# A change to a kernel

A Trainium2 kernel in Tile. Each change is traced through the code before it is run; then its result is given, and at the end why.

## The inputs

From the reference program:

~~~python
D_MODEL = 2048
BATCH = 1
SEQ = 256
DEPTH = 1
D_MIX = D_MODEL
HEAD_DIM = 64
NSA_HEADS = 16
NSA_KV_GROUPS = 2
NSA_REP = NSA_HEADS // NSA_KV_GROUPS
NSA_WIDTH = NSA_HEADS * HEAD_DIM
KV_WIDTH = NSA_KV_GROUPS * HEAD_DIM
CMP_BLOCK = 32
CMP_STRIDE = 16
CMP_HIDDEN = 256
SEL_BLOCK = 64
SEL_TOPK = 16
WINDOW = 512
Q_BLOCK = 128
FORCED_SCORE = 1.0e4
SSM_WIDTH = D_MIX - NSA_WIDTH
SSM_HEADDIM = 64
SSM_HEADS = SSM_WIDTH // SSM_HEADDIM
SSM_GROUPS = 4
SSM_REP = SSM_HEADS // SSM_GROUPS
SSM_STATE = 128
CONV_WIDTH = 4
CHUNK = 256
XBC_WIDTH = SSM_WIDTH + 2 * SSM_GROUPS * SSM_STATE
ROPE_THETA = 500000.0
ROT_DIM = HEAD_DIM // 4
N_EXPERT_GROUPS = 4
EXPERTS_PER_GROUP = 8
N_EXPERTS = N_EXPERT_GROUPS * EXPERTS_PER_GROUP
EXPERT_TOPK = 2
D_EXPERT = 512
MOE_BLOCK = 128
DEEPNORM_ALPHA = (2 * DEPTH) ** 0.25
DEEPNORM_BETA = (8 * DEPTH) ** -0.25
NORM_EPS = 1e-5
PROJ_WIDTHS = (NSA_WIDTH, 6 * KV_WIDTH, 3 * NSA_HEADS, SSM_WIDTH, XBC_WIDTH, SSM_HEADS)
~~~

The reference program's inputs, by name, type and shape:

~~~text
x: float32 [1, 256, 2048]
positions: int32 [1, 256]
w_in: float32 [1, 2048, 4928]
cmp_k_pe: float32 [1, 32, 64]
cmp_k_w1: float32 [1, 2048, 256]
cmp_k_b1: float32 [1, 256]
cmp_k_w2: float32 [1, 256, 64]
cmp_v_pe: float32 [1, 32, 64]
cmp_v_w1: float32 [1, 2048, 256]
cmp_v_b1: float32 [1, 256]
cmp_v_w2: float32 [1, 256, 64]
conv_w: float32 [1, 4, 1, 2048]
conv_b: float32 [1, 2048]
dt_bias: float32 [1, 16]
a_log: float32 [1, 16]
d_skip: float32 [1, 16]
ssm_norm_w: float32 [1, 1024]
w_out: float32 [1, 2048, 2048]
ln1_g: float32 [1, 2048]
ln1_b: float32 [1, 2048]
w_router_group: float32 [1, 2048, 4]
b_router_group: float32 [1, 4]
w_router_expert: float32 [1, 2048, 32]
b_router_expert: float32 [1, 32]
w_gate: float32 [1, 32, 2048, 512]
w_up: float32 [1, 32, 2048, 512]
w_down: float32 [1, 32, 512, 2048]
ln2_g: float32 [1, 2048]
ln2_b: float32 [1, 2048]
~~~

## The kernel

This version passes the check below. Parts that the changes do not touch are left out, as marked.

~~~python
import math
from contextlib import ExitStack
import numpy as np
import concourse.bass as bass
import concourse.tile as tile
from concourse import mybir
from concourse._compat import with_exitstack
F32 = mybir.dt.float32
F32R = mybir.dt.float32r
BF16 = mybir.dt.bfloat16
I32 = mybir.dt.int32
AF = mybir.ActivationFunctionType
OP = mybir.AluOpType
X = mybir.AxisListType.X
PSUM = bass.MemoryType.PSUM
P = 128
T = 256
D = 2048
KT = D // P
NEG = -1.0e30
ALPHA = 2.0 ** 0.25
EPS = 1e-5
TINY = float(np.finfo(np.float32).tiny)
INV_FREQ = (np.float32(500000.0) ** (-np.arange(0, 16, 2, dtype=np.float32) / np.float32(16))).astype(np.float32)
TWO_PI_1 = 6.28125
TWO_PI_2 = float(np.float32(2 * math.pi - 6.28125))
TWO_PI_3 = float(np.float32(2 * math.pi - 6.28125 - float(np.float32(2 * math.pi - 6.28125))))
MAGIC = 12582912.0
NE = 32
CAP = 64
FE = 512
NBLK = 7
RAW = (0, 1, 2, 3)
SPLIT = ((4, 5), (6, 7), (8, 9))
XT_HI, XT_LO = (10, 11), (12, 13)
QS = (14, 15)
KS = 16
YN_HI, YN_LO = 17, 18
XBC = (19, 20)
XTOK = (19, 20)
EARLY, CMP = 16, 19
CW1 = ((14, 15), (17, 18))
KHL, QHL = 20, (17, 20)
DXS, U2, ZS = 14, 15, 16
YS_HI, YS_LO = 10, 11
ACC = (12, 13)
HP = (10, 11)
RT = 19
XGS = 19
RING = (20, 14, 16, 15, 21, 22, 23, 17, 18, 0, 1, 2, 3, 8, 9, 4, 5, 6, 7) + ACC
WORK = 23
CHUNKS = ["a", "kv", "q0", "q1", "x0", "x1", "x2", "x3", "z0", "z1"]
COLUMNS = [("conv_w", 64), ("conv_b", 16), ("ssm_norm_w", 8), ("cmp_k_b1", 2), ("cmp_v_b1", 2),
           ("cmp_k_pe", 16), ("cmp_v_pe", 16), ("ln1_g", 16), ("ln1_b", 16)]
def bcast_rows(ap, n=P):
    return bass.AP(tensor=ap.tensor, offset=ap.offset, ap=[[0, n]] + [list(d) for d in ap.ap])
@with_exitstack
def block_kernel(ctx: ExitStack, tc: tile.TileContext, I: dict, out: bass.AP):
    nc = tc.nc
    pe, dve, act, pool = nc.tensor, nc.vector, nc.scalar, nc.gpsimd
    consts = ctx.enter_context(tc.tile_pool(name="consts", bufs=1))
    big = ctx.enter_context(tc.tile_pool(name="big", bufs=1))
    ps = ctx.enter_context(tc.tile_pool(name="ps", bufs=1, space=PSUM))
    ctx.enter_context(tc.manual_schedule())
    BANKS = {"acc": 3, "s": 2, "t": 2, "o": 1}
    def bank(tag, name, dt=F32):
        return ps.tile([P, 512], dt, name=name, tag=tag, bufs=BANKS[tag])
    extra = {}
    def slot(i, name, dt=F32):
        if i > 20:
            return extra[0].tile([P, 2048], dt, name=name, tag=f"s{i}")
        return big.tile([P, 2048], dt, name=name, tag=f"s{i}")
    def f(ap):
        return ap.bitcast(F32)
    x_raw = [slot(XTOK[h], f"xraw{h}") for h in range(2)]
    def load_x(c):
        nc.sync.dma_start(x_raw[c // 2][:, 1024 * (c % 2):1024 * (c % 2) + 1024], I["x_t"][c])
    early = slot(EARLY, "early")
    ident = consts.tile([P, P], F32, name="ident")
    dve.memset(ident, 1.0)
    pool.affine_select(ident, ident, pattern=[[1, P]], compare_op=OP.is_equal, fill=0.0, base=0,
                       channel_multiplier=-1)
    fctx = ExitStack()
    fr = fctx.enter_context(tc.tile_pool(name="front", bufs=1))
    wk = fctx.enter_context(tc.tile_pool(name="fwork", bufs=2))
    pos_i = fr.tile([P, 2], I32, name="pos_i")
    nc.scalar.dma_start(pos_i, I["positions"][0].rearrange("(a p) -> p a", p=P))
    posc_i = fr.tile([16, 1], I32, name="posc_i")
    dve.memset(posc_i, 0)
    pa = I["positions"]
    nc.scalar.dma_start(posc_i[0:15, :], bass.AP(tensor=pa.tensor, offset=pa.offset + 31, ap=[[16, 15], [1, 1]]))
    heads = fr.tile([P, 48], F32, name="heads")
    dtb, nega, dsk = [heads[:, 16 * j:16 * j + 16] for j in range(3)]
    columns = fr.tile([P, 284], F32, name="columns")
    pcol, cw2v = columns[:, :156], columns[:, 156:].rearrange("p (k c) -> p k c", k=2)
    off, at = {}, 0
    for n, r in COLUMNS:
        off[n] = at
        at += r
    def load_small():
        nc.scalar.dma_start(heads, bcast_rows(I["heads"]))
        nc.scalar.dma_start(columns, I["columns"])
    def load_small2():
        nc.sync.dma_start(ln1.rearrange("p j k -> p (j k)"), I["ln1_pk"])
    identb = fr.tile([P, P], BF16, name="identb")
    identr = fr.tile([P, P], F32R, name="identr")
    maskb = fr.tile([P, P], BF16, name="maskb")
    dve.memset(maskb, 0.0)
    pool.affine_select(maskb, maskb, pattern=[[-1, P]], compare_op=OP.is_ge, fill=NEG, base=0,
                       channel_multiplier=1)
    sel = early[:, 1568:1696].rearrange("p (j c) -> p j c", j=2)
    dve.memset(sel, 1.0)
    for j in range(2):
        pool.affine_select(sel[:, j], sel[:, j], pattern=[[-2, 64]], compare_op=OP.is_equal, fill=0.0, base=-j,
                           channel_multiplier=1)
    tri = fr.tile([P, T], F32, name="tri")
    dve.memset(tri, 1.0)
    pool.affine_select(tri, tri, pattern=[[1, T]], compare_op=OP.is_ge, fill=0.0, base=0,
                       channel_multiplier=-1)
    cm01 = fr.tile([P, 2, 16], F32, name="cm01")
    dve.memset(cm01, 1.0)
    pool.affine_select(cm01, cm01, pattern=[[P, 2], [-16, 16]], compare_op=OP.is_ge, fill=0.0, base=-31,
                       channel_multiplier=1)
    blockm = fr.tile([P, 8], F32, name="blockm")
    dve.memset(blockm, 1.0)
    pool.affine_select(blockm, blockm, pattern=[[-16, 8]], compare_op=OP.is_ge, fill=0.0, base=0,
                       channel_multiplier=1)
    pool.affine_select(blockm, blockm, pattern=[[16, 8]], compare_op=OP.is_ge, fill=0.0, base=15,
                       channel_multiplier=-1)
    oh2 = early[:64, 1408:1440].rearrange("p (j c) -> p j c", j=2)
    dve.memset(oh2, 1.0)
    for j in range(2):
        pool.affine_select(oh2[:, j], oh2[:, j], pattern=[[-1, 16]], compare_op=OP.is_equal, fill=0.0, base=-32 * j,
                           channel_multiplier=1)
    psel2 = early[:, 1280:1408].rearrange("p (j v c) -> p j v c", j=2, v=2)
    dve.memset(psel2, 1.0)
    for j in range(2):
        pool.affine_select(psel2[:, j], psel2[:, j], pattern=[[-64, 2], [-1, 32]], compare_op=OP.is_equal, fill=0.0,
                           base=-32 * j, channel_multiplier=1)
    psel = early[:, 1696:1760].rearrange("p (v c) -> p v c", v=2)
    dve.tensor_add(psel, psel2[:, 0], psel2[:, 1])
    ones = consts.tile([P, P], F32, name="ones")
    dve.memset(ones, 1.0)
    onesb = consts.tile([P, P], BF16, name="onesb")
    dve.memset(onesb, 1.0)
    strictb = consts.tile([P, P], BF16, name="strictb")
    dve.memset(strictb, 1.0)
    pool.affine_select(strictb, strictb, pattern=[[1, P]], compare_op=OP.is_gt, fill=0.0, base=0,
                       channel_multiplier=-1)
    epsc = consts.tile([P, 1], F32, name="epsc")
    dve.memset(epsc, EPS)
    slots = consts.tile([P, P], F32, name="slots")
    pool.iota(slots, pattern=[[1, P]], base=1, channel_multiplier=0, allow_small_or_imprecise_dtypes=True)
    desc = consts.tile([P, NE], F32, name="desc")
    pool.iota(desc, pattern=[[-1, NE]], base=NE, channel_multiplier=0, allow_small_or_imprecise_dtypes=True)
    bi = consts.tile([P, 8], F32, name="bi")
    pool.iota(bi, pattern=[[1, 8]], base=0, channel_multiplier=0, allow_small_or_imprecise_dtypes=True)
    ln1 = consts.tile([P, 2, KT], F32, name="ln1")
    dve.tensor_copy(identb, ident)
    dve.tensor_copy(identr, ident)
    cmneg = fr.tile([P, 2, 16], F32, name="cmneg")
    dve.tensor_scalar(cmneg, cm01, -1.0, -NEG, op0=OP.add, op1=OP.mult)
    ohr = fr.tile([64, 16], F32R, name="ohr")
    dve.tensor_add(ohr, oh2[:, 0], oh2[:, 1])
    pieces = [(n, 320 if n == "a" else 512, k4) for n in CHUNKS for k4 in range(4)]
    pieces += [(f"o{h}{c}", 512, 2 * h + k4) for h in range(2) for c in range(4) for k4 in range(2)]
    NP = len(pieces)
    raws, splits = {}, {}
    def load(i):
        if i >= NP:
            return
        n, w, k4 = pieces[i]
        t = slot(RAW[i % 4], f"raw{i}")[:, :4 * w]
        nc.sync.dma_start(t, I["w_a"][i] if n == "a" else I["w_dense"][i - 4])
        raws[i] = t.rearrange("p (k c) -> p k c", k=4)
    def split(i, half=None):
        if i >= NP:
            return
        n, w, k4 = pieces[i]
        if half != 1:
            hi = slot(SPLIT[i % 3][0], "w_hi", F32R).rearrange("p (k c) -> p k c", k=4)
            lo = slot(SPLIT[i % 3][1], "w_lo", F32R).rearrange("p (k c) -> p k c", k=4)
            splits[i] = hi, lo
        hi, lo = splits[i]
        for eng, ks in ((dve, slice(0, 2)), (pool if i > 3 else dve, slice(2, 4)))[0 if half is None else half:None if half is None else half + 1]:
# ... lines 186 to 195 left out
    def split_x(c):
        raw = x_raw[c // 2].rearrange("p (k t) -> p k t", t=T)
        for j in range(2):
            k = slice(4 * (c % 2) + 2 * j, 4 * (c % 2) + 2 * j + 2)
            hi = xh[c // 2][:, k]
            act.copy(hi, raw[:, k])
            dve.tensor_tensor(xl[c // 2][:, k], raw[:, k], f(hi), op=OP.subtract)
    cw1 = []
    def load_cw1(j):
        kv, h = j // 2, j % 2
        if h == 0:
            cw1.append([])
        t = slot(CW1[kv][h], "cw1")
        nc.sync.dma_start(t, I["cmp_w1"][j])
        cw1[kv].append(t.rearrange("p (k c) -> p k c", c=256))
    cs = fr.tile([P, 2, 2, 8], F32, name="cs")
    csc = fr.tile([16, 1, 2, 8], F32, name="csc")
    def rope_table(tab, pos, n, cols, name):
        pf = fr.tile([n, cols, 1], F32, name=name + "_pf")
        dve.tensor_copy(pf[:, :, 0], pos)
        ang = wk.tile([n, cols, 2, 8], F32, name=name + "_ang", tag="qrt")
        for j in range(8):
            dve.tensor_scalar(ang[:, :, :, j], pf.to_broadcast([n, cols, 2]), float(INV_FREQ[j]), None, op0=OP.mult)
        k = wk.tile([n, cols, 2, 8], F32, name=name + "_k", tag="qrs")
# ... lines 220 to 230 left out
    def rope(dst, src, cos, sin, tmp):
        x1, x2 = src[..., 0:8], src[..., 8:16]
        dve.tensor_mul(tmp[..., 0:8], x2, sin)
        dve.tensor_mul(tmp[..., 8:16], x1, sin)
        dve.tensor_mul(dst[..., 0:8], x1, cos)
        dve.tensor_mul(dst[..., 8:16], x2, cos)
        dve.tensor_sub(dst[..., 0:8], dst[..., 0:8], tmp[..., 0:8])
        dve.tensor_add(dst[..., 8:16], dst[..., 8:16], tmp[..., 8:16])
    pacc = {}
    yh, yl = {}, {}
    def xk(tl, kt):
        return tl[kt // 8][:, kt % 8]
    def mm(i):
# ... lines 244 to 251 left out
        if n[0] in "xz":
            for j in range(4):
# ... lines 254 to 257 left out
                for k in range(4):
                    kt = 4 * k4 + k
                    pe.matmul(dst, hi[:, k, s], xk(xh, kt), start=(first and k == 0 and j % 2 == 0), stop=False,
                              skip_group_check=True)
                    pe.matmul(dst, hi[:, k, s], xk(xl, kt), start=False, stop=False, skip_group_check=True)
                    pe.matmul(dst, lo[:, k, s], xk(xh, kt), start=False, stop=(last and k == 3),
                              skip_group_check=True)
        else:
# ... lines 266 to 268 left out
            for c, a in [(c, a) for c in cuts for a in range(2)]:
# ... lines 270 to 273 left out
                for k in range(4):
# ... lines 275 to 278 left out
                    else:
                        th, tl = xk(xh, kt)[:, s], xk(xl, kt)[:, s]
                    pe.matmul(dst, th, hi[:, k, c], start=(first and k == 0), stop=False, skip_group_check=True)
                    pe.matmul(dst, tl, hi[:, k, c], start=False, stop=False, skip_group_check=True)
                    pe.matmul(dst, th, lo[:, k, c], start=False, stop=(last and k == 3), skip_group_check=True)
                if i == NP - 1:
                    final_sums(c, a, pb[a][:, c])
        if last and i < NP - 1:
            evac(n, 1, pacc.pop(n)[1])
    def half_done(i, n, last):
        split(i + 2, 1)
        if last and i < NP - 1:
            evac(n, 0, pacc[n][0])
        for fn, args in mid.get(i, []):
            fn(*args)
    cmp_ = {}
    gates = fr.tile([P, 2, 16, 3], F32, name="gates")
    dt = fr.tile([P, 2, 16], F32, name="dt")
    v_sb = fr.tile([P, 2, 2, P], F32, name="v_sb")
# ... lines 298 to 300 left out
    acc = {}
    stats = consts.tile([P, 2, 8, 6], F32, name="stats")
    def conv(q4, b, p):
        cw0, cb0 = off["conv_w"], off["conv_b"]
        col = lambda r, ct: pcol[:, r + ct:r + ct + 1]
        cts = [4 * q4 + 2 * b + j for j in range(2)]
        src = [p[:, j * T:(j + 1) * T] for j in range(2)]
        dst = [xbc[q4 // 2][:, ct % 8] for ct in cts]
        for j in range(2):
            act.activation(dst[j], src[j], AF.Identity, scale=col(cw0 + 48, cts[j]), bias=col(cb0, cts[j]))
        for s in (1, 2, 3):
            for j in range(2):
                dve.scalar_tensor_tensor(dst[j][:, s:], src[j][:, :T - s], col(cw0 + 16 * (3 - s), cts[j]),
                                         dst[j][:, s:], op0=OP.mult, op1=OP.add)
    def evac_q(n, a, pq):
        p = pq.rearrange("p (h d) -> p h d", d=64)
        if a == 0:
            qhl[n] = slot(QHL[int(n[1])], "qhl", F32R).rearrange("p (a h u d) -> p a h u d", a=2, h=8, u=2)
        qr = wk.tile([P, 8, 64], F32, name="qr", tag="w2")
        act.activation(qr, p, AF.Copy, scale=0.125)
        tmp = wk.tile([P, 8, 16], F32, name="qrt")
        src = wk.tile([P, 8, 16], F32, name="qrs")
        dve.tensor_scalar(src, p[:, :, 0:16], 0.125, None, op0=OP.mult)
        rope(qr, src, cs[:, a, 0:1, :].to_broadcast([P, 8, 8]), cs[:, a, 1:2, :].to_broadcast([P, 8, 8]), tmp)
        qrs[n, a] = qr
    def split_q(n, a):
        qr, qh = qrs.pop((n, a)), qhl[n][:, a]
        act.copy(qh[:, :, 0], qr)
        dve.tensor_tensor(qh[:, :, 1], qr, f(qh[:, :, 0]), op=OP.subtract)
    def evac(n, a, pb):
# ... lines 331 to 337 left out
        elif n == "kv":
# ... lines 339 to 342 left out
            kr = wk.tile([P, 2, 2, 64], F32, name="kr", tag="w2")
            act.copy(kr, pk)
            dve.tensor_copy(v_sb[:, a], p[:, :, 1, :])
            tmp = wk.tile([P, 2, 2, 16], F32, name="krt", tag="qrt")
# ... lines 347 to 374 left out
    def final_sums(cut, a, p):
        h = cut.start // 256
        v = acc[a][:, 1536 + cut.start:1536 + cut.stop]
        dve.tensor_add(v, v, p)
        if h == 1 and a == 0:
            for b in range(2):
                sums_t(3, b, (0, 1))
        dve.bn_stats(stats[:, a, 6 + h], v)
    dta = fr.tile([P, 2, 16], F32, name="dta")
    nacs = fr.tile([P, 2, 16], F32, name="nacs")
    acr = fr.tile([64, T], F32R, name="acr")
    def gates_dt():
# ... lines 387 to 390 left out
        dneg = fr.tile([P, 2, 16], F32, name="dneg")
# ... lines 392 to 401 left out
    def decay_sums():
        p = bank("t", "p_acs")
        pa_ = p[:, :32].rearrange("p (a h) -> p a h", a=2)
        pe.matmul(pa_[:, 0], tri[:, :P], dta[:, 0], start=True, stop=True)
        pe.matmul(pa_[:, 1], ones, dta[:, 0], start=True, stop=False)
        pe.matmul(pa_[:, 1], tri[:, :P], dta[:, 1], start=False, stop=True)
        dve.tensor_copy(nacs, pa_)
        pat = bank("t", "p_act")[:16, :T]
        pe.matmul(pat, dta[:, 0], tri, start=True, stop=False)
        pe.matmul(pat[:, P:], dta[:, 1], tri[:, :P], start=False, stop=True)
        zero = wk.tile([64, T], F32, name="zero", tag="w1")
        dve.memset(zero, 0.0)
# ... lines 414 to 417 left out
    kcr = fr.tile([P, 2, 2, 16], F32R, name="kcr")
# ... lines 419 to 436 left out
    def cmp_hidden():
        ph = bank("t", "p_hid")[:, :256]
        for i in range(8):
            for kv in range(2):
                for j in range(2):
                    q = 32 * (2 * kv + j)
                    pe.matmul(ph[q:q + 32], kb[kv][:, 2 * i + j].rearrange("p g c -> p (g c)"),
                              cw1[kv][i // 4][:, (2 * i + j) % 8], start=(i == 0), stop=(i == 7),
                              skip_group_check=True)
        hs = wk.tile([P, 256], F32, name="hs", tag="w1")
        act.copy(hs, ph)
        cmp_[1] = hs
    def cmp_gelu():
# ... lines 450 to 454 left out
        for kv in range(2):
            b0 = off["cmp_k_b1" if kv == 0 else "cmp_v_b1"]
            ht = fr.tile([P, 2, 2, 16], F32, name=f"hidT{kv}")
# ... lines 458 to 462 left out
    def cmp_keys():
# ... lines 464 to 470 left out
        tmpc = fr.tile([16, 2, 16], F32, name="kct")
# ... lines 472 to 475 left out
    def cmp_keys_t():
        kc2 = cmp_[2]
        pkt = bank("t", "p_kct")[:, :32].rearrange("p (g c) -> p g c", g=2)
        for g in range(2):
            pe.transpose(pkt[:, g], kc2[:, g].rearrange("p u d -> p (u d)"), ident[:16, :16])
        dve.tensor_copy(kcr[:, :, 0], pkt)
        dve.tensor_tensor(kcr[:, :, 1], pkt, f(kcr[:, :, 0]), op=OP.subtract)
    vcb, pcT = {}, {}
    def cmp_values_rep(g):
        vcb["rep"] = wk.tile([P, 2, 8, 16], F32, name="rep", tag="w1")
        dve.tensor_copy(vcb["rep"], hidT[1][:, :, g, None, :].to_broadcast([P, 2, 8, 16]))
    def cmp_values(g):
        rep = vcb.pop("rep")
        vcb[g] = fr.tile([P, 8, 64], F32, name=f"vcb{g}")
        pvc = bank("t", "p_vc")[:, :64]
        for m in range(2):
            pe.matmul(pvc, rep[:, m].rearrange("p r c -> p (r c)"), cw2v[:, m], start=(m == 0), stop=(m == 1))
        dve.tensor_tensor(vcb[g], pvc[:, None, :].to_broadcast([P, 8, 64]),
                          blockm[:, :, None].to_broadcast([P, 8, 64]), op=OP.mult)
    ks_ = {}
    qs = {}
    def keys_t(a):
        if a == 0:
            ks_[0] = slot(KS, "kst", F32R).rearrange("p (h y g t) -> p h y g t", h=2, y=2, g=2)
        for h in range(2):
            pt = bank("t", "p_kt", F32R)
            for j in range(4):
                pe.transpose(pt[:, j * P:(j + 1) * P], khl[0][:, a, h, j].rearrange("p u d -> p (u d)"), identr)
            (act.copy if h else dve.tensor_copy)(
                ks_[0][:, h, :, :, a * P:(a + 1) * P], f(pt).rearrange("p (y g t) -> p y g t", y=2, g=2))
    def queries_t(half, a):
        if a == 0:
            qs[half] = slot(QS[half], f"qs{half}", F32R).rearrange("p (h t) -> p h t", t=T)
        for j in range(2):
            pt = bank("t", "p_qt", F32R)
            for h in range(4):
                pe.transpose(pt[:, h * P:(h + 1) * P], qhl[f"q{half}"][:, a, 4 * j + h].rearrange("p u d -> p (u d)"),
                             identr)
            (act.copy if j else dve.tensor_copy)(
                qs[half][:, 4 * j:4 * j + 4, a * P:(a + 1) * P], f(pt).rearrange("p (h t) -> p h t", h=4))
    def cmp_scores(g):
        for a in range(2):
            psc = bank("t", "p_sc")[:, :256].rearrange("p (h u c) -> p h u c", h=8, u=2)
            for h in range(8):
                pe.matmul(psc[:, h], qs[g][:, h, a * P:(a + 1) * P], kcr[:, g].rearrange("p u c -> p (u c)"),
                          start=True, stop=True)
            sc = wk.tile([P, 8, 16], F32, name="sc")
            dve.tensor_tensor(sc, psc[:, :, 0], cmneg[:, a, None, :].to_broadcast([P, 8, 16]), op=OP.add)
            dve.tensor_tensor(sc, sc, psc[:, :, 1], op=OP.add)
            scs[g, a] = sc
    def cmp_softmax(g, a):
        sc = scs[g, a]
        mx = wk.tile([P, 8], F32, name="scm")
# ... lines 529 to 532 left out
        sm = wk.tile([P, 8], F32, name="scs")
# ... lines 534 to 539 left out
    def cmp_probs_t(g):
        pt = bank("t", "p_pct")
        for a in range(2):
            pe.transpose(pt[:, a * P:(a + 1) * P], scs[g, a].rearrange("p h c -> p (h c)"), ident)
        pcT[g] = fr.tile([P, T], F32, name="pcT")
        act.copy(pcT[g], pt[:, :T])
    PR, PT = {}, {}
    def scores(h):
        g, hh = h // 8, h % 8
        pr = wk.tile([P, 2, 2, T], F32, name="pr")
        nm = wk.tile([P, 2, 2], F32, name="nm")
        sm = wk.tile([P, 2, 2], F32, name="sm")
        for a in (1, 0):
            nk = P * (a + 1)
            pS = bank("s", "p_s").rearrange("p (y t) -> p y t", y=2)
            for u in range(2):
                pe.matmul(pS[:, :, :nk], qs[g][:, hh, a * P:(a + 1) * P], ks_[0][:, u, :, g, :nk], start=(u == 0),
                          stop=False)
            pe.matmul(pS[:, :, nk - P:nk], identb, maskb[:, None, :].to_broadcast([P, 2, P]), start=False, stop=True)
            dve.reduce_max(nm[:, a], pS[:, :, :nk], axis=X, negate=True)
            for y in range(2):
# ... lines 561 to 569 left out
    def probs_t(h):
        pr = PR.pop(h)
        PT[h] = wk.tile([P, 2, 384], F32, name="pT")
        for y in range(2):
            pt = bank("t", "p_pt")[:, :384]
            pe.transpose(pt[:, 0:P], pr[:, 0, y, 0:P], ident)
            pe.transpose(pt[:, P:2 * P], pr[:, 1, y, 0:P], ident)
            pe.transpose(pt[:, 2 * P:3 * P], pr[:, 1, y, P:2 * P], ident)
            (act.copy if y else dve.tensor_copy)(PT[h][:, y], pt)
    def heads_out(hp):
# ... lines 580 to 584 left out
        for y in range(2):
            for u in range(2):
                pe.matmul(po[64 * u:64 * u + 64, :], v_sb[:, 0, y, 64 * g:64 * g + 64], PT[2 * hp + u][:, y, 0:256],
                          start=(y == 0), stop=False, skip_group_check=True)
            for u in range(2):
                pe.matmul(po[64 * u:64 * u + 64, P:], v_sb[:, 1, y, 64 * g:64 * g + 64],
                          PT[2 * hp + u][:, y, 256:384], start=False, stop=False, skip_group_check=True)
        pe.matmul(po, vcb[g][:, 2 * hq:2 * hq + 2].rearrange("p h d -> p (h d)"), pcT[g], start=False, stop=True,
                  skip_group_check=True)
        act.copy(yh["0"][:, hp], po)
        dve.tensor_tensor(yl["0"][:, hp], po, f(yh["0"][:, hp]), op=OP.subtract)
    ssm = {}
    def xbc_silu(h):
        v = xbc[h].rearrange("p c t -> p (c t)")
        act.activation(v, v, AF.Silu)
    def xs_t(j, a):
        if j == 0 and a == 0:
            ssm["dxs"] = slot(DXS, "dxs").rearrange("p (a h d) -> p a h d", a=2, d=64)
        pt = bank("t", "p_xs")
        for i in range(4):
            pe.transpose(pt[:, i * P:(i + 1) * P], xbc[0][:, 4 * j + i, a * P:(a + 1) * P], ident)
        dve.tensor_tensor(ssm["dxs"][:, a, 8 * j:8 * j + 8], pt.rearrange("p (h d) -> p h d", d=64),
                          dt[:, a, 8 * j:8 * j + 8, None].to_broadcast([P, 8, 64]), op=OP.mult)
    def decays(i):
        g = i // 2
        if i % 2 == 0:
# ... lines 611 to 613 left out
            cbm = wk.tile([P, 384], F32, name="cbm", tag="pT")
# ... lines 615 to 621 left out
        dc = wk.tile([P, 2, 384], F32, name="dc", tag="pr")
# ... lines 623 to 630 left out
    def heads_y(i):
# ... lines 632 to 634 left out
        py = bank("o", "p_y")[:, :T]
        for u in range(2):
            pe.matmul(py[64 * u:64 * u + 64, :], dxs[:, 0, 2 * i + u], dc[:, u, :T], start=True, stop=False,
                      skip_group_check=True)
        for u in range(2):
            pe.matmul(py[64 * u:64 * u + 64, P:], dxs[:, 1, 2 * i + u], dc[:, u, T:], start=False, stop=True,
                      skip_group_check=True)
        for u in range(2):
# ... lines 643 to 645 left out
    def z_silu(h):
        z = zs_[0][:, 4 * h:4 * h + 4].rearrange("p c t -> p (c t)")
        act.activation(z, z, AF.Silu)
    def gate_z(g):
        u = ssm["u2"][:, 2 * g:2 * g + 2]
        dve.tensor_mul(u, u, zs_[0][:, 2 * g:2 * g + 2])
    def norm_squares(g):
        u2 = ssm["u2"]
        if g == 0:
            yh["1"] = slot(YS_HI, "ys_hi", F32R).rearrange("p (c t) -> p c t", t=T)
            yl["1"] = slot(YS_LO, "ys_lo", F32R).rearrange("p (c t) -> p c t", t=T)
        ssm["sq", g] = wk.tile([P, 2, T], F32, name="sq", tag="w2")
        act.activation(ssm["sq", g], u2[:, 2 * g:2 * g + 2], AF.Square)
    def norm_var(g):
        sq = ssm.pop(("sq", g))
        pv = bank("t", "p_var")[:, :T]
        for n in range(2):
            pe.matmul(pv, ones, sq[:, n], start=(n == 0), stop=(n == 1))
        rs = wk.tile([P, T], F32, name="rs", tag="w1")
        act.activation(rs, pv, AF.Sqrt, scale=1.0 / 256.0, bias=epsc)
        ssm["rs", g] = rs
    def group_norm(g):
        u2 = ssm["u2"]
        rs = ssm.pop(("rs", g))
        dve.reciprocal(rs, rs)
        nw0 = off["ssm_norm_w"]
        for i in (2 * g, 2 * g + 1):
            dve.scalar_tensor_tensor(u2[:, i], u2[:, i], pcol[:, nw0 + i:nw0 + i + 1], rs, op0=OP.mult, op1=OP.mult)
    def norm_split(g):
        s = slice(2 * g, 2 * g + 2)
        act.copy(yh["1"][:, s], ssm["u2"][:, s])
        dve.tensor_tensor(yl["1"][:, s], ssm["u2"][:, s], f(yh["1"][:, s]), op=OP.subtract)
    def reload_x():
        for a in range(2):
            acc[a] = slot(ACC[a], f"acc{a}")
            nc.sync.dma_start(acc[a], I["x"][a * P:(a + 1) * P])
    rt = {}
    def load_router():
        t = slot(RT, "rt")
        rt["w"] = t[:, :576].rearrange("p (k c) -> p k c", c=36)
        rt["lts"] = t[:, 1744:2000]
        rt["at"] = [t[:, 576 + 512 * j:1088 + 512 * j].rearrange("p (k t) -> p k t", k=4) for j in range(2)]
        rt["bw"] = t[:, 1976:2048].rearrange("p (v c) -> p v c", v=2)
        rt["cw"] = t[:, 1672:1744].rearrange("p (v c) -> p v c", v=2)
        rt["b"] = t[:, 1600:1636]
        rt["sel"] = t[:, 1636:1672]
        nc.sync.dma_start(t[:, :576], I["w_router"])
        nc.sync.dma_start(rt["b"], bcast_rows(I["b_router"]))
    def router_weights():
        tmp = wk.tile([P, KT, 36], F32, name="rtt", tag="pr")
        dve.tensor_add(rt["sel"], ident[:, 0:36], ident[:, 64:100])
        pool.tensor_tensor(tmp, rt["w"], pcol[:, 140:156, None].to_broadcast([P, KT, 36]), op=OP.mult)
        dve.tensor_reduce(rt["bw"][:, 1], tmp.rearrange("p k c -> p c k"), axis=X, op=OP.add)
        pool.tensor_tensor(rt["w"], rt["w"], pcol[:, 124:140, None].to_broadcast([P, KT, 36]), op=OP.mult)
        dve.tensor_reduce(rt["bw"][:, 0], rt["w"].rearrange("p k c -> p c k"), axis=X, op=OP.add)
    def router_sums():
        pw = bank("t", "p_rw")[:, :72]
        pe.matmul(pw, ones, rt["bw"].rearrange("p v c -> p (v c)"), start=True, stop=True)
        dve.tensor_scalar(rt["cw"][:, 0], pw[:, :36], -1.0, None, op0=OP.mult)
        dve.tensor_tensor(rt["cw"][:, 1], pw[:, 36:], rt["b"], op=OP.add)
    def sums_t(c, a, ks=(0, 1, 2, 3)):
        pt = bank("t", "p_at")
        for k in ks:
            pe.transpose(pt[:, k * P:(k + 1) * P], acc[a][:, c * 512 + k * P:c * 512 + (k + 1) * P], ident)
        s = slice(ks[0], ks[-1] + 1)
        act.copy(rt["at"][a][:, s], pt.rearrange("p (k t) -> p k t", k=4)[:, s])
    def router(c, a, ks):
        for k in ks:
            pe.matmul(rt["lg"][:, a], rt["at"][a][:, k], rt["w"][:, 4 * c + k], start=False, stop=(k == 3),
                      skip_group_check=True)
    def router_t(c):
        if c == 0:
            rt["lt"] = bank("s", "p_lt")[:, :T]
        for k2, a, u in [(k2, a, u) for k2 in (0, 2) for a in range(2) for u in range(2)]:
            k = k2 + u
            pe.matmul(rt["lt"][64 * u:64 * u + 36, a * P:(a + 1) * P], rt["w"][:, 4 * c + k], rt["at"][a][:, k],
                      start=(c == 0 and k < 2 and a == 0), stop=(c == 2 and k > 1), skip_group_check=True)
    def router_back():
        lt = rt["lts"]
        dve.memset(lt, 0.0)
        for u in range(2):
            r = slice(64 * u, 64 * u + 36)
            (act.copy if u else dve.tensor_copy)(lt[r], rt["lt"][r])
    def router_sum():
        rt["lg"] = bank("s", "p_lg")[:, :72].rearrange("p (a c) -> p a c", a=2)
        for a in range(2):
            pe.matmul(rt["lg"][:, a], rt["lts"][:, a * P:(a + 1) * P], rt["sel"], start=(a == 0), stop=False,
                      skip_group_check=True)
    fill, mid = {}, {}
    def at_mid(i, fn, *args):
        mid.setdefault(i, []).append((fn, args))
    def at_piece(i, fn, *args):
        fill.setdefault(i, []).append((fn, args))
    at_mid(0, split_x, 2)
    at_mid(1, split_x, 3)
    at_piece(2, rope_table, cs, pos_i, P, 2, "cs")
    at_piece(3, rope_table, csc, posc_i, 16, 1, "csc")
    at_piece(4, cmp_blocks, 0)
    at_piece(5, cmp_blocks, 1)
    at_piece(5, gates_dt)
    for j in range(4):
        at_piece(3 + j, load_cw1, j)
    at_piece(7, load_small2)
    at_mid(8, decay_sums)
    at_mid(10, cmp_hidden)
    at_piece(10, cmp_gelu)
    at_piece(11, keys_t, 0)
    at_piece(11, cmp_values_rep, 0)
    at_mid(12, cmp_keys)
    at_mid(12, cmp_values, 0)
    at_mid(12, cmp_values_rep, 1)
    at_piece(12, keys_t, 1)
    at_piece(11, split_q, "q0", 0)
    at_mid(12, split_q, "q0", 1)
    at_piece(12, queries_t, 0, 0)
    at_mid(14, cmp_keys_t)
    at_mid(14, cmp_values, 1)
    at_piece(13, queries_t, 0, 1)
    at_mid(15, cmp_scores, 0)
    at_piece(15, split_q, "q1", 0)
    at_mid(16, split_q, "q1", 1)
    at_mid(16, cmp_softmax, 0, 0)
    at_mid(17, cmp_softmax, 0, 1)
    at_mid(18, cmp_probs_t, 0)
    at_mid(19, queries_t, 1, 0)
    at_mid(20, queries_t, 1, 1)
    at_mid(21, cmp_scores, 1)
    at_mid(22, cmp_softmax, 1, 0)
    at_mid(23, cmp_softmax, 1, 1)
    for h in range(16):
        at_piece(16 + h, probs_t, h)
        if h % 2:
            at_piece(17 + h, heads_out, h // 2)
    at_mid(25, cmp_probs_t, 1)
    for h in range(16):
        at_piece(14 + h, scores, h)
    at_mid(25, xbc_silu, 0)
    at_mid(32, xbc_silu, 1)
    for j in range(2):
        for a in range(2):
            at_mid((28, 29, 30, 32)[2 * j + a], xs_t, j, a)
    for i in range(8):
        at_piece(34 + i, decays, i)
        at_piece(36 + i, heads_y, i)
    at_piece(39, reload_x)
    at_mid(37, z_silu, 0)
    at_mid(41, z_silu, 1)
    for g in range(4):
        at_piece((39, 40, 42, 43)[g], gate_z, g)
        at_piece(41 + g, norm_squares, g)
        at_mid(43 + g, norm_var, g)
        at_piece(43 + g, group_norm, g)
        at_mid(45 + g if g < 3 else 47, norm_split, g)
    at_piece(44, load_router)
    at_piece(46, router_weights)
    at_mid(48, router_sums)
    for c in range(3):
        for a in range(2):
            at_mid(50 + 2 * c, sums_t, c, a)
        at_piece(50 + 2 * c, router_t, c)
    at_piece(54, router_back)
    at_mid(55, router_sum)
    wgate, wup, wdown, wdown_last = I["w_gate"], I["w_up"], I["w_down"], I["w_down_last"]
    LASTP = NE // 2 - 1
    DOWN = [(c, 512 * c, 512) for c in range(4)]
    DOWN_LAST = [(c // 2, 256 * c, 256) for c in range(8)]
    GU = [(k, 4) for k in range(0, KT, 4)], [(k, 2) for k in range(0, KT, 2)]
    items = []
    for pr in range(NE // 2):
        gu = [(nm, src, 2 * pr + u, q) for nm, src in (("g", wgate), ("u", wup)) for q in GU[pr == LASTP] for u in range(2)]
        dn = [("d", wdown, 2 * pr + u, (lo, w)) for c, lo, w in (DOWN_LAST if pr == LASTP else DOWN) for u in range(2)]
        items += gu[:14] + dn[:5] + gu[14:] + dn[5:] if pr == 0 else gu + dn
        if pr == LASTP - 2:
            items.append(("row", None, -1, None))
    ring = {"next": 0, "tiles": {}, "free": list(RING)}
    def second(i):
        return items[i][2] == 2 * LASTP + 1
    def ring_load(n=1):
        for i in range(ring["next"], min(ring["next"] + n, len(items))):
            nm, src, e, q = items[i]
            if second(i):
                at, t = ring["open"]
            else:
                at = ring["free"].pop(0)
                t = slot(at, "w" + nm)
                ring["open"] = at, t
            ring["next"] = i + 1
            ring["tiles"][nm, e, q] = t, at
            if nm == "row":
                nc.sync.dma_start(t[:8, :512], I["ln2_rows"])
                continue
            if e // 2 == LASTP:
                t = t[:, 1024 * (e % 2):1024 * (e % 2) + 1024]
            if nm == "d":
                lo, w = q
                nc.sync.dma_start(t, src[e, lo // 512] if w == 512 else wdown_last[e - 2 * LASTP, lo // w])
                t = t.rearrange("p (f d) -> p f d", f=4)
            else:
                nc.sync.dma_start(t, src[e, q[0] // 4][:, q[0] % 4 * FE:(q[0] % 4 + q[1]) * FE])
                t = t.rearrange("p (k f) -> p k f", f=FE)
            ring["tiles"][nm, e, q] = t, at
    def ring_take(*key):
        t, at = ring["tiles"].pop(key)
        shared = any(o == at for _, o in ring["tiles"].values())
        if at not in ACC and at != WORK and not shared:
            ring["free"].append(at)
        return t
    def ring_fill():
        while ring["next"] < len(items) and (ring["free"] or second(ring["next"])):
            ring_load()
    split_x(0)
    split(0)
    load_small()
    split_x(1)
    split(1)
    for i in range(NP):
        split(i + 2, 0)
        mm(i)
        for fn, args in fill.get(i, []):
            fn(*args)
        if i == 44:
            ring_load(3)
        if i == 48:
            fctx.close()
            extra[0] = ctx.enter_context(tc.tile_pool(name="extra", bufs=1))
            mo = ctx.enter_context(tc.tile_pool(name="moe", bufs=1))
            mw = ctx.enter_context(tc.tile_pool(name="mwork", bufs=1))
            gb1 = mo.tile([8, 512], F32, name="gb1", tag="gb1")
            nc.sync.dma_start(gb1, I["ln1_rows"])
            descf = mo.tile([P, NE], F32, name="descf")
            dve.tensor_scalar(descf, desc, 1.0 / 64.0, None, op0=OP.mult)
            ring_load(6)
    ring_load(len(RING) - 11)
    hpm = {a: slot(HP[a], f"hp{a}").rearrange("p (k q) -> p k q", q=P) for a in range(2)}
    def norm_stats(st, name):
        mv = mo.tile([P, 2, 2], F32, name="mv" + name)
        for a in range(2):
            dve.bn_aggr(mv[:, a], st[:, a])
        rstd = mo.tile([P, 2], F32, name="rstd" + name)
        act.activation(rstd, mv[:, :, 1], AF.Sqrt, bias=epsc)
        dve.reciprocal(rstd, rstd)
        nmr = mo.tile([P, 2], F32, name="nmr" + name)
        return mv[:, :, 0], rstd, nmr
    lg = mo.tile([P, 2, 36], F32, name="lg")
    sums_t(3, 0, (2, 3))
    router(3, 0, (0, 1))
    sums_t(3, 1, (2, 3))
    router(3, 1, (0, 1))
    mean, rstd, nmr = norm_stats(stats, "1")
    alid = mo.tile([8, 8], F32, name="alid")
    dve.tensor_scalar(alid, ident[:8, :8], ALPHA, None, op0=OP.mult)
    for a in range(2):
        router(3, a, (2, 3))
    hv = [hpm[a].rearrange("p k q -> p q k") for a in range(2)]
    av = [acc[a].rearrange("p (q k) -> p q k", k=KT) for a in range(2)]
    for a in range(2):
        dve.scalar_tensor_tensor(lg[:, a], rt["cw"][:, 0], mean[:, a:a + 1], rt["lg"][:, a], op0=OP.mult, op1=OP.add)
    for a in range(2):
        dve.scalar_tensor_tensor(lg[:, a], lg[:, a], rstd[:, a:a + 1], rt["cw"][:, 1], op0=OP.mult, op1=OP.add)
    dve.scalar_tensor_tensor(nmr, mean, -1.0, rstd, op0=OP.mult, op1=OP.mult)
    for c in range(4):
        for a in range(2):
            act.activation(hv[a][:, :, 4 * c:4 * c + 4], av[a][:, :, 4 * c:4 * c + 4], AF.Identity,
                           scale=rstd[:, a:a + 1], bias=nmr[:, a:a + 1])
    RES = {}
    def res_rows(j, tag="acc"):
        RES[j] = bank(tag, "p_row")
        pe.matmul(RES[j], alid[:, j:j + 1].to_broadcast([8, P]), gb1, start=True, stop=True)
    FIRST = (0, 1)
    for j in FIRST:
        res_rows(j)
    def residual(j, a):
        c = j % 4
        v = acc[a][:, 512 * c:512 * c + 512]
        if j < 4:
            t = v if c in FIRST else bank("acc", "p_rt")
            dve.tensor_tensor(t.rearrange("p (q k) -> p q k", k=KT), hv[a][:, 32 * c:32 * c + 32],
                              RES[j].rearrange("p (q k) -> p q k", k=KT), op=OP.mult)
            if c not in FIRST:
                dve.tensor_add(v, v, t)
        else:
            dve.tensor_tensor(v, v, RES[j], op=OP.add)
    def small_t(name, shape, dt_=F32):
        return mo.tile([P] + list(shape), dt_, name=name)
    mg = small_t("mg", [2])
    dve.reduce_max(mg, lg[:, :, 0:4], axis=X)
    key4 = small_t("key4", [2, 4])
    for a in range(2):
        dve.scalar_tensor_tensor(key4[:, a], lg[:, a, 0:4], mg[:, a:a + 1], desc[:, :4], op0=OP.is_equal, op1=OP.mult)
    kg = small_t("kg", [2])
    dve.reduce_max(kg, key4, axis=X)
    dve.tensor_tensor(key4, key4, kg[:, :, None].to_broadcast([P, 2, 4]), op=OP.not_equal)
    el = small_t("el", [2, NE])
    for a in range(2):
        dve.scalar_tensor_tensor(el[:, a].rearrange("p (g e) -> p g e", g=4), key4[:, a, :, None].to_broadcast([P, 4, 8]),
                                 NEG, lg[:, a, 4:36].rearrange("p (g e) -> p g e", g=4), op0=OP.mult, op1=OP.add)
    top = small_t("top", [2, 8])
    key = small_t("key", [2, NE])
    topk = small_t("topk", [2, 8])
    Mb = small_t("Mb", [2, NE], BF16)
    for a in range(2):
        dve.max(top[:, a], el[:, a])
    for a in range(2):
        dve.scalar_tensor_tensor(key[:, a], el[:, a], top[:, a, 1:2], descf, op0=OP.is_ge, op1=OP.mult)
    for a in range(2):
        dve.scalar_tensor_tensor(key[:, a], el[:, a], top[:, a, 1:2], key[:, a], op0=OP.is_gt, op1=OP.add)
    for a in range(2):
# ... lines 953 to 956 left out
    pe.matmul(prk[:, 0], strictb, Mb[:, 0], start=True, stop=True)
    pe.matmul(prk[:, 1], onesb, Mb[:, 0], start=True, stop=False)
    pe.matmul(prk[:, 1], strictb, Mb[:, 1], start=False, stop=True)
    pe.matmul(prk[:, 2], onesb, Mb[:, 0], start=True, stop=False)
    pe.matmul(prk[:, 2], onesb, Mb[:, 1], start=False, stop=True)
    R = small_t("R", [2, NE])
    dve.scalar_tensor_tensor(R, prk[:, 0:2], 1.0, Mb, op0=OP.add, op1=OP.mult)
    SEL, SW = {}, {}
    def one_hots(pr):
        S = mw.tile([P, 2, P], F32, name="S", bufs=2)
        dve.tensor_tensor(S.rearrange("p a (u s) -> p a u s", u=2), slots[:, None, None, :CAP].to_broadcast([P, 2, 2, CAP]),
                          R[:, :, 2 * pr:2 * pr + 2, None].to_broadcast([P, 2, 2, CAP]), op=OP.is_equal)
        SEL[pr] = S
    def gather(dst, S, c, tags=("t",)):
        pgs = [bank(t, "p_g") for t in tags]
        at = lambda k: pgs[k * len(tags) // 4][:, k * P:(k + 1) * P]
        for k in range(4):
            for a in range(2):
                pe.matmul(at(k), hpm[a][:, 4 * c + k], S[:, a], start=(a == 0), stop=(a == 1))
        for k in range(4):
            kk = 4 * c + k
            if c % 2:
                act.activation(dst[:, kk], at(k), AF.Identity, scale=ln1[:, 0, kk:kk + 1], bias=ln1[:, 1, kk:kk + 1])
            else:
                dve.tensor_scalar(dst[:, kk], at(k), ln1[:, 0, kk:kk + 1], ln1[:, 1, kk:kk + 1], op0=OP.mult, op1=OP.add)
    def weights_t(pr):
        S = SEL.pop(pr)
# ... lines 984 to 989 left out
        swT = mw.tile([P, T], F32R, name="swT")
        wsl = mw.tile([P, 1], F32, name="wsl")
# ... lines 992 to 995 left out
    def weighted(py, wsl, i):
        w = py.shape[-1]
        hi, lo = [WK[0][:, 512 * j:512 * j + w] for j in (i % 2, 2 + i % 2)]
        act.activation(hi, py, AF.Copy, scale=wsl)
        dve.scalar_tensor_tensor(lo, py, wsl, f(hi), op0=OP.mult, op1=OP.subtract)
        return hi, lo
    def combine(swT, ys, lo, w, fin=None, init=False):
        s = slice(lo, lo + w)
        for a in range(2):
# ... lines 1005 to 1014 left out
    def sums_first(lo, w):
        pcs = [bank("acc", "p_co")[:, :w] for _ in range(2)]
        for a in range(2):
            pe.matmul(pcs[a], ident, acc[a][:, lo:lo + w], start=True, stop=False)
        return pcs
    def combine_last(pcs, swT, ys, lo, w):
        for y, part in enumerate(ys):
            for a in range(2):
                pe.matmul(pcs[a], swT[:, a * P:(a + 1) * P], part, start=False, stop=(y == 1))
        for a in range(2):
            dve.bn_stats(st2[:, a, lo // 256], pcs[a])
            act.copy(acc[a][:, lo:lo + w], pcs[a])
    def hidden(pg, pu, xg):
        am, aT = xg[:, 8:12].rearrange("p k s -> p (k s)"), xg[:, 12:16]
        act.activation(am, pg, AF.Silu)
        dve.tensor_mul(am, am, pu)
        yield
        pt = bank("o", "p_ht")
        for q in range(4):
            pe.transpose(pt[:, q * P:(q + 1) * P], am[:, q::4], ident)
        act.copy(aT, pt.rearrange("p (q s) -> p q s", q=4))
        yield aT
    WK = {}
# ... lines 1038 to 1089 left out
    def split_rows2():
        raw = ring_take("row", -1, None)[:8, :512]
        gb["rows"] = mo.tile([64, 512], F32R, name="gb2", tag="gb1")
        gb["one"] = mo.tile([64, 8], F32R, name="one2")
        dve.memset(f(gb["rows"]), 0.0)
        dve.tensor_add(gb["one"], ident[:64, 0:8], ident[:64, 32:40])
        act.copy(gb["rows"][:8], raw)
        dve.tensor_tensor(gb["rows"][32:40], raw, f(gb["rows"][:8]), op=OP.subtract)
    def rows2(j):
        if j % 4 == 0:
            gb[j // 4] = slot(ring["free"].pop(0), f"row{j // 4}")
        p = bank("acc", "p_row")
        pe.matmul(p, gb["one"][:40, j:j + 1].to_broadcast([40, P]), gb["rows"][:40], start=True, stop=True)
        act.copy(gb[j // 4][:, 512 * (j % 4):512 * (j % 4) + 512], p)
    st2 = mo.tile([P, 2, 8, 6], F32, name="st2")
# ... lines 1105 to 1119 left out
    for pr in range(NE // 2):
# ... lines 1121 to 1142 left out
        if pr == 0:
            for a in range(2):
                acc[a] = slot(ACC[a], f"sum{a}")
            for j in FIRST:
                for a in range(2):
# ... lines 1148 to 1158 left out
                              stop=(q == 3), skip_group_check=True)
            ring_fill()
            ys = weighted(py, SW[pr][1], i)
            if late:
                combine(*late)
            if pr < LASTP and c in (0, 3):
                gather(xg, SEL[pr + 1], 2 + (c == 3))
            late = (SW[pr][0], ys, lo, w, pr == LASTP, pr == 0 and c not in FIRST)
        if pr < LASTP:
            combine(*late)
        else:
            combine_last(sums_first(*late[2:4]), *late[:4])
        SW.pop(pr)
    OVER = ring["free"][:4]
    nblk = nc.values_load(tabi[0:1, 8:9], min_val=0, max_val=NBLK)
    ov = mw
    with tc.For_i(0, nblk, 1) as b:
        e = nc.values_load(tabi[0:1, bass.ds(b, 1)], engines=[mybir.EngineType.SP], min_val=0, max_val=NE - 1)
        indb = ov.tile([P, NE], F32, name="indb")
        dve.tensor_copy(indb, ind[:, bass.ds(b, 1), :].rearrange("p o e -> p (o e)"))
        baseb = ov.tile([P, 1], F32, name="baseb")
        dve.tensor_copy(baseb, base[:, bass.ds(b, 1)])
        S = ov.tile([P, 2, P], F32, name="oS", tag="S", bufs=2)
        rs = ov.tile([P, 2, 2], F32, name="ors")
        for a in range(2):
            t1 = ov.tile([P, NE], F32, name="ot1")
            dve.tensor_mul(t1, R[:, a], indb)
            dve.reduce_sum(rs[:, a, 0:1], t1, axis=X)
            dve.tensor_sub(rs[:, a, 0:1], rs[:, a, 0:1], baseb)
            dve.tensor_mul(t1, wt[:, a], indb)
            dve.reduce_sum(rs[:, a, 1:2], t1, axis=X)
            dve.tensor_scalar(S[:, a], slots, rs[:, a, 0:1], None, op0=OP.is_equal)
        xg = slot(XGS, "oxg").rearrange("p (k s) -> p k s", s=P)
        for c in range(4):
            gather(xg, S, c)
        pt = bank("o", "p_sw")
        for a in range(2):
            pe.transpose(pt[:, a * P:(a + 1) * P], S[:, a], ident)
        for a in range(2):
            pe.matmul(pt[:, T:T + 1], S[:, a], rs[:, a, 1:2], start=(a == 0), stop=(a == 1), skip_group_check=True)
        swT = ov.tile([P, T], F32R, name="oswT", tag="swT")
        wsl = ov.tile([P, 1], F32, name="owsl", tag="wsl")
        act.copy(swT, pt[:, :T])
        act.copy(wsl, pt[:, T:T + 1])
        pg, pu = bank("s", "p_gate"), bank("s", "p_up")
        n = 0
        for src, pp in ((wgate, pg), (wup, pu)):
            for q in range(4):
                t = slot(OVER[n % 4], "w_o")
                n += 1
                nc.sync.dma_start(t, src[bass.ds(e, 1), q].rearrange("o p x -> p (o x)"))
                t = t.rearrange("p (k f) -> p k f", f=FE)
                for k in range(4):
                    kk = 4 * q + k
                    pe.matmul(pp, xg[:, kk], t[:, k], start=(kk == 0), stop=(kk == KT - 1))
        hid = hidden(pg, pu, slot(XGS, "oam").rearrange("p (k s) -> p k s", s=P))
        next(hid)
        aT = next(hid)
        for c in range(4):
            t = slot(OVER[n % 4], "w_o")
            n += 1
            nc.sync.dma_start(t, wdown[bass.ds(e, 1), c].rearrange("o p x -> p (o x)"))
            t = t.rearrange("p (f d) -> p f d", f=4)
            py = bank("acc", "p_dn")
            for q in range(4):
                pe.matmul(py, aT[:, q], t[:, q], start=(q == 0), stop=(q == 3))
            ys = weighted(py, wsl, c)
            combine(swT, ys, 512 * c, 512, True)
    mean, rstd, nmr = norm_stats(st2, "2")
    dve.scalar_tensor_tensor(nmr, mean, -1.0, rstd, op0=OP.mult, op1=OP.mult)
    units = [(a, slice(c * 512, (c + 1) * 512)) for a in range(2) for c in range(4)]
    def normed(i):
        a, s = units[i]
        act.activation(acc[a][:, s], acc[a][:, s], AF.Identity, scale=rstd[:, a:a + 1], bias=nmr[:, a:a + 1])
    def scaled(i):
        a, s = units[i]
        v = acc[a][:, s]
        if i % 2 == 0:
            dve.scalar_tensor_tensor(v, v, mean[:, a:a + 1], gb[0][:, s], op0=OP.subtract, op1=OP.mult)
        else:
            dve.tensor_mul(v, v, gb[0][:, s])
    def shifted(i):
        a, s = units[i]
        v = acc[a][:, s]
        if i % 2 == 0:
            dve.scalar_tensor_tensor(v, v, rstd[:, a:a + 1], gb[1][:, s], op0=OP.mult, op1=OP.add)
        else:
            pool.tensor_tensor(v, v, gb[1][:, s], op=OP.add)
    def store(i):
        a, s = units[i]
        nc.sync.dma_start(out[0][a * P:(a + 1) * P, s], acc[a][:, s])
    for i in (1, 3, 5, 7):
        normed(i)
    for fn, i in ((scaled, 0), (shifted, 0), (scaled, 1), (shifted, 1), (scaled, 3), (shifted, 3), (scaled, 2), (scaled, 5),
                  (shifted, 5), (shifted, 2), (scaled, 7), (shifted, 7), (scaled, 4), (shifted, 4), (scaled, 6),
                  (shifted, 6)):
        fn(i)
    for i in (0, 1, 3, 2, 5, 4, 7, 6):
        store(i)
_INS = ['x', 'positions', 'w_in', 'cmp_k_pe', 'cmp_k_w1', 'cmp_k_b1', 'cmp_k_w2', 'cmp_v_pe', 'cmp_v_w1',
        'cmp_v_b1', 'cmp_v_w2', 'conv_w', 'conv_b', 'dt_bias', 'a_log', 'd_skip', 'ssm_norm_w', 'w_out', 'ln1_g',
        'ln1_b', 'w_router_group', 'b_router_group', 'w_router_expert', 'b_router_expert', 'w_gate', 'w_up',
        'w_down', 'ln2_g', 'ln2_b']
def _laid_out(inputs):
    v = {name: np.asarray(inputs[name]) for name in _INS}
    flat = lambda name: v[name].reshape(-1)
    rows = lambda m: m.reshape(-1, 4, P, m.shape[1]).transpose(0, 2, 1, 3).reshape(-1, P, 4 * m.shape[1])
    w_in, w_out, x = v["w_in"][0], v["w_out"][0], v["x"][0]
    a = {"x": x, "positions": v["positions"], "x_t": rows(np.ascontiguousarray(x.T))}
    a["w_a"] = rows(np.concatenate([w_in[:, 1024:1280], w_in[:, 1792:1840], w_in[:, 4912:4928]], axis=1))
    at = {"kv": 1280, "q0": 0, "q1": 512, "z0": 1840, "z1": 2352}
    at.update({f"x{j}": 2864 + 512 * j for j in range(4)})
    dense = [rows(w_in[:, at[n]:at[n] + 512]) for n in CHUNKS[1:]]
    dense += [rows(w_out[1024 * h:1024 * h + 1024, 512 * c:512 * c + 512]) for h in range(2) for c in range(4)]
    a["w_dense"] = np.concatenate(dense)
    k_tiles = lambda m: m.reshape(-1, P, m.shape[1]).transpose(1, 0, 2).reshape(P, -1)
    a["cmp_w1"] = np.stack([k_tiles(v[n][0][1024 * h:1024 * h + 1024]) for n in ("cmp_k_w1", "cmp_v_w1") for h in range(2)])
    a["cmp_w2"] = k_tiles(v["cmp_k_w2"][0])
    cols = np.concatenate([flat(n) for n, _ in COLUMNS]).reshape(-1, P).T
    a["columns"] = np.concatenate([cols, k_tiles(v["cmp_v_w2"][0])], axis=1)
    a["heads"] = np.concatenate([flat("dt_bias"), flat("a_log"), flat("d_skip")])
    a["w_router"] = k_tiles(np.concatenate([v["w_router_group"][0], v["w_router_expert"][0]], axis=1))
    a["b_router"] = np.concatenate([flat("b_router_group"), flat("b_router_expert")])
    a["ln1_pk"] = np.concatenate([flat("ln1_g").reshape(P, KT), flat("ln1_b").reshape(P, KT)], axis=1)
    a["ln1_rows"] = np.concatenate([flat("ln1_g"), flat("ln1_b")]).reshape(8, 512)
    a["ln2_rows"] = np.concatenate([flat("ln2_g"), flat("ln2_b")]).reshape(8, 512)
    for name in ("w_gate", "w_up"):
        a[name] = v[name][0].reshape(NE, P, 4, 4 * FE).transpose(0, 2, 1, 3)
    down = v["w_down"][0].reshape(NE, P, 4, D)
    cut = lambda m, n: m.reshape(len(m), P, 4, n, D // n).transpose(0, 3, 1, 2, 4).reshape(len(m), n, P, -1)
    a["w_down"], a["w_down_last"] = cut(down, 4), cut(down[-2:], 8)
    return {name: np.ascontiguousarray(m) for name, m in a.items()}
def kernel(**inputs):
    import concourse.bacc as bacc
    from concourse.bass_utils import run_bass_kernel_spmd
    nc = bacc.Bacc("TRN2", target_bir_lowering=False, num_devices=1)
    arrays, aps = {}, {}
    for name, a in _laid_out(inputs).items():
        arrays["in_" + name] = a
        aps[name] = nc.dram_tensor("in_" + name, a.shape, mybir.dt.from_np(a.dtype), kind="ExternalInput").ap()
    out = nc.dram_tensor("out", (1, T, D), F32, kind="ExternalOutput").ap()
    with tile.TileContext(nc) as tc:
        block_kernel(tc, aps, out)
    r = run_bass_kernel_spmd(nc, [arrays], core_ids=[0])
    return r.results[0]["out"]
~~~

## The check

Each version is built for the chip and then run in the instruction-level simulator with its race detector on. The run must end, and the outputs must be finite and agree with the reference within bounds. A version can fail by a data race, a semaphore race, a deadlock, NaN or inf, wrong values, a read of memory that it has not written, or a refusal by the build. The simulator fills memory that was never written with NaN and refuses most reads of bytes that still belong to an earlier tile. Tile gives a tile its slot at its first write; tiles of one tag take their slots in the order in which the code first writes them, while other ready work may be reordered; a deadlock over slots is found when the kernel is built.

## Change 1, to the kernel above

~~~diff
--- before.py
+++ after.py
@@ -47,7 +47,7 @@
 HP = (10, 11)
 RT = 19
 XGS = 19
-RING = (20, 14, 16, 15, 21, 22, 23, 17, 18, 0, 1, 2, 3, 8, 9, 4, 5, 6, 7) + ACC
+RING = (20, 14, 16, 15, 21, 22, 23, 24, 17, 18, 0, 1, 2, 3, 8, 9, 4, 5, 6, 7) + ACC
 WORK = 23
 CHUNKS = ["a", "kv", "q0", "q1", "x0", "x1", "x2", "x3", "z0", "z1"]
 COLUMNS = [("conv_w", 64), ("conv_b", 16), ("ssm_norm_w", 8), ("cmp_k_b1", 2), ("cmp_v_b1", 2),
@@ -1291,7 +1291,7 @@
 def kernel(**inputs):
     import concourse.bacc as bacc
     from concourse.bass_utils import run_bass_kernel_spmd
-    nc = bacc.Bacc("TRN2", target_bir_lowering=False, num_devices=1)
+    nc = bacc.Bacc("TRN2", target_bir_lowering=False, num_devices=1, dynamic_dma_scratch_size=1024)
     arrays, aps = {}, {}
     for name, a in _laid_out(inputs).items():
         arrays["in_" + name] = a
~~~

### Trace

1. Hunk by hunk.
 - Hunk 1 inserts 24 in `RING` after 23. It touches the new tag `s24` in pool `extra` and shifts every later ring entry by one item; `len(RING)` goes from 21 to 22.
 - Hunk 2 passes `dynamic_dma_scratch_size=1024` to `bacc.Bacc`. It touches the DMA scratch carveout in SBUF.

2. Space. `slot(24, ...)` takes `extra[0].tile([P, 2048], dt, ...)`, 8192 bytes per partition. The Trainium skill's SBUF page puts the descriptor scratch at 16 KiB per partition, used by software-generated DMAs. If the argument counts bytes per partition, 16384 - 1024 = 15360 bytes come back, more than 8192. So hunk 2 pays for hunk 1.

3. Does any DMA need the scratch? Printed transfers are issued as `nc.sync.dma_start` or `nc.scalar.dma_start`. On `pool` stand only `affine_select`, `iota` and `tensor_tensor`. No printed transfer uses the software rings, so the small scratch starves nothing.

4. Does `s24` exist when first loaded? At `i == 44`, `ring_load(3)` takes 20, 14, 16. At `i == 48`, `extra[0]` is made, then `ring_load(6)` takes 15, 21, 22, 23, 24, 17 (before: 15, 21, 22, 23, 17, 18). Slot 24 comes after the pool's creation, and closes.

5. After the loop, `ring_load(len(RING) - 11)` is 11 loads instead of 10: slots 18, 0, 1, 2, 3, 8, 9, 4, 5, 6, 7. In total 3 + 6 + 11 = 20 loads, items 0 to 19, and `free` is left as [12, 13], that is `ACC`. Before, 19 loads left the same two. Slot 23 still receives item 6, so `WORK` gets the same weight tile as before.

6. Which items now land in `ACC`? For `pr == 0`, `gu` has 2 names x 4 quarters x 2 experts = 16 entries, `dn` has 4 x 2 = 8. `items += gu[:14] + dn[:5] + gu[14:] + dn[5:]` gives items 0-13 `gu`, 14-18 `dn[0..4]`, 19 and 20 `gu[14]`, `gu[15]`, 21-23 `dn[5..7]`. Before: 19 items preceded `ACC`, so slots 12 and 13 got items 19 and 20, the last two `u` tiles. After: item 19 goes to slot 7, item 20 (`gu[15]`) to slot 12, item 21 (`dn[5]`) to slot 13. `dn` order is c0u0, c0u1, c1u0, c1u1, c2u0, c2u1, so `dn[5]` is the down weight of expert 1, column block c = 2.

7. Could a freed slot get in ahead? `ring_take` appends to the end of `free`, `ring_load` pops from the front; 12 and 13 are at the front. Item 21 gets 13 whatever frees come after. `ring_fill` loops while `free` is non-empty, so it does not stop between 20 and 21.

8. Who needs slot 13 next? In `pr == 0`: `acc[a] = slot(ACC[a], f"sum{a}")`, then the loop `for j in FIRST: for a in range(2):`, whose body is left out. `residual` with c in `FIRST` writes `v`, the new `sum` tile, on `dve`. That block precedes the printed down tail (`weighted`, then `combine(*late)`). Before, slots 12 and 13 held `u` weights, whose matmuls end before `hidden` yields, hence before any down product.

9. Is the release of the slot 13 weight independent of `sum1`? Tile `sum1` may be written only after the reader of `dn[5]`, a `pe` matmul for c = 2. Ahead of it on the tensor queue stand the late `combine` calls for c = 0, which multiply `ys` from `weighted`. `weighted` issues `dve.scalar_tensor_tensor(lo, ...)`, behind the `residual` writes on `dve`. Under `manual_schedule` these queues keep code order. So: `residual(.., 1)` waits for the c = 2 matmul, that matmul stands behind `combine` of c = 0, which waits for `weighted`, which waits behind `residual` on DVE. A cycle.

10. Could the order be the other way, `sum1` written before item 21 is loaded? Then `dn[5]`'s load would wait for release of `sum1`, whose accessors run on through later combines, themselves behind the c = 2 product. That also closes into a cycle. The left-out lines decide the exact place of `ring_fill`, not this dependence.

11. Remaining places. `rows2` pops `free` and `OVER = ring["free"][:4]` may name 24, which lives in the still-open `extra`. `XGS` 19 is not in `RING`. These close.

12. Forecast: the space side closes in steps 2 and 3. The ring shift puts a later-read down weight into slot 13, which the running sums must take first. The slot wait can never be met, on every schedule, and the build should report it.

Verdict before the run: it deadlocks (chance of passing: 8 in 100).

### Result

The version deadlocked.

~~~text
DeadlockException: Deadlock detected!
Tile sum1_4498 (needed by I-4500, InstTensorTensor from kernel.py::922) is waiting for a slot of tag 's13' of pool 'big' (bufs=1); all of that tag's slots are held by wd_4311.
Tile p_dn_4547 (needed by I-4548, InstMatmult from kernel.py::1158) is waiting for a slot of tag 'acc' of pool 'ps' (bufs=3); all of that tag's slots are held by p_dn_4519, p_row_4248, p_row_4250.
Tile wu_4556 (needed by I-4557, InstDMACopy from kernel.py::844) is waiting for a slot of tag 's4' of pool 'big' (bufs=1); all of that tag's slots are held by wd_4199.
If the tiles on a line above must be live at the same time, raise bufs= for their tag or give some of them another tag.
  line 1300, in kernel: with tile.TileContext(nc) as tc:
~~~

## Trying a fix

Steps 6 and 9 found this: `wd_4311` is item 21, `dn[5]`, holding `s13`; `sum1_4498` needs that slot for I-4500. The added 24 shifted `ACC` past the split at `dn[:5]`. Items 20 and 21 must again be `gu[14]` and `gu[15]`, released before the down tail.

~~~diff
--- before.py
+++ after.py
@@ -815,5 +815,5 @@
         gu = [(nm, src, 2 * pr + u, q) for nm, src in (("g", wgate), ("u", wup)) for q in GU[pr == LASTP] for u in range(2)]
         dn = [("d", wdown, 2 * pr + u, (lo, w)) for c, lo, w in (DOWN_LAST if pr == LASTP else DOWN) for u in range(2)]
-        items += gu[:14] + dn[:5] + gu[14:] + dn[5:] if pr == 0 else gu + dn
+        items += gu[:14] + dn[:6] + gu[14:] + dn[6:] if pr == 0 else gu + dn
         if pr == LASTP - 2:
             items.append(("row", None, -1, None))
~~~

Fourteen `gu` items and six `dn` items fill the twenty slots before `ACC`; `dn[5]` goes to slot 7 and the last two up weights to 12 and 13, as before the change. Their readers finish before the sums are written. Slot 24 and the small scratch stay. The risks are the space total of `extra`, which the deadlock may have hidden, a left-out user of the scratch, and the shifted slot order at the ring's end. None outweighs the restored order. Chance of passing: 80 in 100.

The patched version passed the check.

The pass confirms the recount: with `dn[5]` moved ahead of `gu[14]`, slots 12 and 13 take the last two up weights again, and nothing the deadlock could have hidden failed. The patch cures the fault and gives up no part of the change. The forecast's "Their readers finish before the sums are written" leaned on left-out lines. `dn[:6]` is still a literal, so another ring length needs a new one. The patched version was not run on a chip.

## Why change 1 failed

Items dealt to the two `ACC` slots must be read before `sum0` and `sum1` are first written. The rule comes from `acc[a] = slot(ACC[a], f"sum{a}")`, which stands ahead of the down products, and from the one buffer of each tag. Before the change the literal 5 equalled 21 - 2 - 14, so both slots held `gu[14]` and `gu[15]`; the longer ring needs 22 - 2 - 14 = 6.

On a chip. The build stops while the instructions are being ordered, so no program exists and nothing reaches a chip.

The trace in hindsight. Steps 6, 8 and 9 decided it: the ring recount, `dn[5]` in slot 13, and the cycle between DVE and PE match the message. The recounts in steps 4 to 6 hold.

Step 9 names `combine` for c = 0 as the blocking link. The message shows an earlier one: `p_dn_4547` lacks an `acc` bank, because all three were held.

Step 3's "On `pool` stand only `affine_select`, `iota` and `tensor_tensor`" overlooks `split`, which also picks `pool`; its operation is left out. Step 9's queue order and step 10's alternative lean on left-out lines; the message settles that `wd_4311` came first. The byte reading of the scratch argument in step 2 was an assumption; the patched version, with slot 24 and the small scratch, fits.

To carry over. When a ring of slots grows, recount which load lands in each slot that is later reclaimed for another tile, and check that its reader waits for nothing that stands behind the reclaiming write; adjust any literal split in the load order to match.
